# A change to a kernel

A Trainium2 kernel in raw Bass. Each change is traced through the code before it is run; then its result is given, and at the end why.

## The inputs

From the reference program:

~~~python
D_MODEL = 1024
BATCH = 1
SEQ = 512
DEPTH = 2
N_EVEN = (DEPTH + 1) // 2
N_ODD = DEPTH // 2
M_WIDTH = D_MODEL // 2
M_HEADS = 4
M_HEAD_DIM = M_WIDTH // M_HEADS
M_CONV = 4
QKV_BLOCK = 4
M_CHUNK = 64
S_WIDTH = D_MODEL // 2
S_GROUP = 16
S_GROUPS = S_WIDTH // S_GROUP
S_STATE = 64
DT_MIN = 1e-3
DT_MAX = 1e-1
IN_EVEN = 2 * M_WIDTH + S_WIDTH
MIX_EVEN = M_WIDTH + S_WIDTH
H_EXPAND = 128
H_HEADS = D_MODEL // H_EXPAND
H_WIDTH = H_HEADS * H_EXPAND
H_CHUNK = 64
IN_ODD = 4 * H_WIDTH
D_FF = -(-8 * D_MODEL // (3 * 256)) * 256
EPS = 1e-6
GRID_W = 64
CHUNK = 128
Q_BLOCK = 128
N_HEADS = 8
N_KV_HEADS = 2
HEAD_DIM = 64
GQA_GROUP = N_HEADS // N_KV_HEADS
ATTN_WIDTH = N_HEADS * HEAD_DIM
KV_WIDTH = N_KV_HEADS * HEAD_DIM
SG_HEADS = 8
SG_HEAD_DIM = 64
SG_WIDTH = SG_HEADS * SG_HEAD_DIM
MIX_WIDTH = ATTN_WIDTH + SG_WIDTH
IN_WIDTH = ATTN_WIDTH + 2 * KV_WIDTH + 2 * SG_WIDTH
D_FF_2 = 2816
CONV_W = 3
ROPE_THETA = 10000.0
_drawn_inputs = setup_inputs
def setup_inputs(seed=0):
    out = dict(first_inputs(seed))
    for name, value in second_inputs(seed + 1).items():
        if name != "x":
            out[name + "_2"] = value
    return out
def setup_inputs(seed=0):
    import zlib
    import numpy as np
    out = dict(_drawn_inputs(seed))
    spreads = {}
    factors = {'ab_conv_b': 3.871,
     'ab_a_re': 8.0,
     'ab_b_glu': 8.0,
     'c_lb_raw': 7.497,
     'q_norm_g_2': 7.096,
     'k_norm_g_2': 7.112,
     'sg_norm_g_2': 6.507,
     'sg_b_2': 3.343,
     'conv_b_2': 5.971}
    for name, (base, spread) in spreads.items():
        noise = np.random.default_rng([zlib.crc32(name.encode()), seed]).standard_normal(out[name].shape)
        drawn = base * np.exp(spread * noise) if base else spread * noise
        out[name] = __import__('jax').numpy.asarray(drawn.astype(out[name].dtype))
    for name, factor in factors.items():
        out[name] = (out[name] * factor).astype(out[name].dtype)
    return out
~~~

## The kernel

This version passes the check below. Parts that the changes do not touch are left out, as marked.

~~~python
from contextlib import ExitStack, contextmanager
import numpy as np
import concourse.bass as bass
from concourse import mybir
F32 = mybir.dt.float32
F32R = mybir.dt.float32r
ALU = mybir.AluOpType
ACT = mybir.ActivationFunctionType
AX = mybir.AxisListType
P = 128
SEQ = 512
D = 1024
KD = D // P
TT = SEQ // P
D_FF = 2816
KF = D_FF // P
# ... lines 17 to 23 stand in the diff
BY_VECTOR = tuple(u for u in range(UNITS) if u % 5 in (1, 3))
AB_ORDER = (0, 1, 2, 3, 8, 9, 10, 11, 4, 5, 6, 7)
PARTNERS = (4, 0, 1, 2, 3)
# ... lines 27 to 43 left out
GROUPS, GW, STATE = 32, 16, 64
# ... lines 45 to 48 left out
HEAD = 64
# ... lines 50 to 57 left out
def plan_rows():
    at = 0
    for name, count in (("norm", 64), ("attn_norm", 16), ("ffn_norm", 16), ("conv_w", 16), ("conv_b", 4),
                        ("mh_gain", 4), ("skip", 4), ("s5_d", 4),
                        ("b_glu", 4), ("lb_raw", 16), ("c_gain", 8), ("attn_gain", 8), ("sg_gain", 8),
# ... lines 63 to 97 left out
class Count:
    def __init__(self):
        self.seen, self.shift = {}, {}
    def __call__(self, sem, by=1):
        self.seen[sem.name] = self.seen.get(sem.name, 0) + by
        return self.now(sem)
    def now(self, sem):
        value = self.seen.get(sem.name, 0)
        return value if sem.name not in self.shift else self.shift[sem.name] + value
    @contextmanager
    def loop(self, eng, times, per):
        before = dict(self.seen)
# ... lines 110 to 118 left out
def program(nc, a):
    ctx = ExitStack()
    with ctx:
# ... lines 122 to 129 left out
        def sem(name):
            return ctx.enter_context(nc.semaphore(name))
# ... lines 132 to 144 left out
        shifted, ident, ones = lead[:, 0:2 * P], lead[:, P:2 * P], lead[:, 2 * P:3 * P]
# ... lines 146 to 159 left out
        small = place("small", [P, 256])
# ... lines 161 to 164 left out
        def m(name, shape, kb, dt=F32):
            assert M0 + 1024 * kb + 4 * int(np.prod(shape[1:])) <= M1, name
            return place(name, shape, dt, at=M0 + int(1024 * kb))
# ... lines 168 to 201 left out
        s5_v = place("s5_v", [P, 16, GROUPS])
# ... lines 203 to 226 left out
        value_mean = small[:, 48:48 + TT]
        den_col, var_col, dev_col, scale_col, square_col = (
            small[:, 64 + 16 * v:80 + 16 * v].rearrange("p (h t) -> p h t", h=M_HEADS) for v in range(5))
        gate_sum = small[:, 152:152 + 96].rearrange("p (m g) -> p m g", m=12)
# ... lines 231 to 257 left out
        mixed = m("mixed", [P, SEQ], 44)
# ... lines 259 to 263 left out
        prob = tmp
        prob_t = [m("prob_t0", [P, TT, SEQ], 64), m("prob_t1", [P, TT, SEQ], 26),
                  hm("prob_t2", [P, TT, SEQ], 0), hm("prob_t3", [P, TT, SEQ], 16)]
        qk_sq = m("qk_sq", [P, 5, SEQ], 72)
        oa_parts = m("oa_parts", [P, 4, 2, SEQ], 72, F32R)
# ... lines 269 to 279 stand in the diff
        head_dev = small[:, 64:64 + 40]
        head_scale = small[:, 152:152 + 40]
        gate_dev = small[:, 104:104 + 32]
# ... lines 283 to 289 stand in the diff
        us_dram = nc.dram_tensor("us_dram", [4 * P, STEP, CH], F32, kind="Internal").ap()
        ys_dram = nc.dram_tensor("ys_dram", [4 * P, STEP, CH], F32, kind="Internal").ap()
        bank_free = [sem(f"bank{b}_free") for b in range(8)]
# ... lines 293 to 306 left out
        inv_ready, scale_ready, pool_step, pool_part = (sem(k) for k in ("inv_ready", "scale_ready", "pool_step", "pool_part"))
# ... lines 308 to 319 left out
        qk_squared, qk_in, qk_summed, qk_rooted, qk_inverted, qk_spread, k_turned, q_turned = (
            sem(f"qk_{k}") for k in ("squared", "in", "summed", "rooted", "inverted", "spread", "k", "q"))
# ... lines 322 to 324 left out
            sem(k) for k in ("vv_in", "sgw_turned", "sgw_copied", "vv_turned", "vv_copied", "vv_summed", "vv_rooted",
                             "vv_normal", "gate_mixed", "gated_ready"))
# ... lines 327 to 335 stand in the diff
            sem(f"lstm_{k}") for k in ("soft_ready", "tops_ready", "stab_ready", "low_row", "column_out", "top_out",
                                       "diag_ready", "weight_ready", "scored", "weighed"))
# ... lines 338 to 342 left out
        out_turned, out_ready, out_copied, out_stored = (sem(f"out_{k}") for k in ("turned", "ready", "copied", "stored"))
# ... lines 344 to 347 left out
        parts = [["ab_in", "ab_glu", "ab_out"], ["ffn1", "ffn2"], ["c_in", "c_out"], ["ffn1", "ffn2"],
# ... lines 349 to 352 left out
        N_SLABS = sum(SIZE[s] for part in parts for s in part)
        def col(name, i=0):
            c = ROWS[name] + i
            return par[:, c:c + 1]
# ... lines 357 to 366 left out
        def load_twice(queue, landed, src, first):
            r, b = first % P, first // P
            for h in range(2):
                queue.dma_start(rows[r:r + src.shape[0], b, HEAD * h:HEAD * h + HEAD], src).then_inc(landed, 16)
# ... lines 371 to 373 left out
        def _(sp):
# ... lines 375 to 399 left out
            def pairs(w, v, at):
# ... lines 401 to 455 left out
            def ffn(i):
                pairs(a["ffn_w1"][i], a["ffn_w3"][i], 0)
# ... lines 458 to 463 left out
            def conv_ffn(i):
                pairs(a["w_up_2"][i], a["w_up_2"][i], D_FF)
# ... lines 466 to 476 left out
        def _(pool):
            n = Count()
            load_rows(pool, gains_in, a["norm_g"].rearrange("l j (k p) -> (l j k) p", p=P), ROWS["norm"])
            def add_squares(sq, ring=KD):
                n(sq_ready, 1)
                for k in range(1, KD - 1):
                    pool.wait_ge(sq_ready, n(sq_ready))
                    if k > 1:
                        pool.wait_ge(pool_step, n(pool_step))
# ... lines 486 to 507 stand in the diff
                pool.wait_ge(top_ready, n(top_ready))
                nc.gpsimd.tensor_scalar(shift[:, c:c + 1], top_score[:, c:c + 1], -1.0, head_scale[:, k:k + 1],
                                        ALU.mult, ALU.mult).then_inc(max_ready, 1)
            pool.wait_ge(raw_full[RING - 1], 16)
            for key, name in (("attn_norm_g_2", "attn_norm"), ("ffn_norm_g_2", "ffn_norm"), ("ab_conv_b", "conv_b"),
                              ("ab_mh_gain", "mh_gain"), ("ab_skip", "skip"), ("ab_d", "s5_d"), ("ab_b_glu", "b_glu"),
                              ("c_lb_raw", "lb_raw"), ("c_g_gain", "c_gain"), ("attn_out_g_2", "attn_gain"),
# ... lines 515 to 544 left out
            for i in range(2):
# ... lines 546 to 550 left out
                for h in range(8):
                    pool.dma_start(sgb[HEAD * (h % 2):HEAD * (h % 2) + HEAD, h // 2],
                                   a["sg_b_2"][i, h].partition_broadcast(HEAD)).then_inc(late_in, 16)
                pool.wait_ge(qk_in, i + 1)
                for place_, j in enumerate(PARTNERS):
                    moved = qk_moved[place_ % 2]
                    if place_ >= 2:
                        pool.wait_ge(moved, n.now(moved))
                    if place_ == 4:
                        pool.wait_ge(q_roped, 4 * i + 1)
                    for r in range(8):
                        to, at_ = (P // 8) * r, (P // 8) * (r ^ 1)
# ... lines 563 to 579 stand in the diff
            n = Count()
            at = {"slab": 0, "bank": 0}
            def take(b):
                pe.wait_ge(bank_free[b], n(bank_free[b]))
                return bank[b]
            def product(hi, lo, slabs, tiles, last=None, halfway=None, turn_at=KD // 2, each=None):
                for _ in range(tiles):
                    out = take(at["bank"] % RING)
                    kt = 0
                    for many in slabs:
                        s = at["slab"] % RING
                        pe.wait_ge(lo_done, n(lo_done))
                        for k in range(many):
                            if last and kt == sum(slabs) - 1:
                                pe.wait_ge(*last)
# ... lines 595 to 608 left out
            def products(hi, lo, slabs, tiles, last=None):
                times = tiles // RING
                per = [(lo_done, RING * len(slabs))] + [(bank_free[b], 1) for b in range(RING)]
                if times == 1:
                    product(hi, lo, slabs, RING, last)
                    return
                with n.loop(pe, times, per):
                    product(hi, lo, slabs, RING, last)
                at["slab"] += (times - 1) * RING * len(slabs)
                at["bank"] += (times - 1) * RING
            def spin(out, times):
                for _ in range(times):
                    nc.tensor.matmul(out[:, 0:P], ident, ident, start=True, stop=True)
# ... lines 622 to 684 left out
            for t in range(TT + 1):
# ... lines 686 to 691 left out
                if t == 1:
                    pe.wait_ge(gains_in, 16 * row_dmas[gains_in])
                    nc.tensor.transpose(take(7)[:, 0:GAINS], rows[0:GAINS, 0], ident[0:GAINS, 0:GAINS]).then_inc(gains_turned, 1)
# ... lines 695 to 717 left out
            def turn_rows():
# ... lines 719 to 721 left out
                for b in range(ROW_BLOCKS):
                    r, c = block_rows(b), P * (b % 4)
                    nc.tensor.transpose(outs[b // 4][:, c:c + r], rows[0:r, b], ident[0:r, 0:r]).then_inc(par_turned, 1)
            def project():
# ... lines 726 to 729 left out
                nc.tensor.transpose(take(3)[:, 0:2 * GROUPS], s5_rows[:], ident[0:2 * GROUPS, 0:2 * GROUPS]).then_inc(s5_rows_turned, 1)
# ... lines 731 to 852 left out
            def tops(h):
                out = take(TOP_BANKS[h])
                nc.tensor.matmul(out[:], ident[0:M_HEADS, h:h + 1].to_broadcast([M_HEADS, P]), rowv[:, 3], start=True, stop=True).then_inc(top_out, 1)
# ... lines 856 to 1011 left out
            def gated(i):
# ... lines 1013 to 1058 left out
                def mix(j):
# ... lines 1060 to 1063 left out
                    for t in range(TT):
                        for hh in range(2):
                            mm = nc.tensor.matmul(out[HEAD * hh:HEAD * hh + HEAD, t * P:(t + 1) * P],
                                                  vv_tok[:, t, (2 * j + hh) * HEAD:(2 * j + hh + 1) * HEAD],
                                                  sgw_t[:, 2 * j + hh], start=True, stop=True)
# ... lines 1069 to 1076 left out
                def values(j, t):
                    b = VALUE_BANKS[i][j % 2]
# ... lines 1079 to 1082 left out
                    q = slice(t * P, (t + 1) * P)
                    for s in range(TT):
                        for h in (2 * j, 2 * j + 1):
                            r = HEAD * (h % 2)
                            mm = nc.tensor.matmul(out[r:r + HEAD, q], v_tok[:, s, HEAD * (h // 4):HEAD * (h // 4) + HEAD],
                                                  prob_t[h % 4][:, s, q], start=(s == 0), stop=(s == TT - 1))
                    if t == TT - 1:
                        mm.then_inc(head_done, 1)
                def turn_values():
                    out = take(5)
                    pe.wait_ge(v_in, n(v_in))
# ... lines 1094 to 1117 stand in the diff
                    if u == 1:
                        turn_values()
                    j, piece = (u - TT - 1) // (2 * TT), (u - TT - 1) % (2 * TT)
                    if j == 3:
                        values(3, piece)
                    elif j >= 0 and piece % 2:
# ... lines 1124 to 1132 stand in the diff
                first = at["bank"]
                def half(out, s, k0, k, hi, lo):
                    for w, v in ((w_hi, hi), (w_lo, hi), (w_hi, lo)):
# ... lines 1136 to 1141 left out
                for k in range(4):
                    pe.wait_ge(ua_split, n(ua_split))
# ... lines 1144 to 1148 left out
                pe.wait_ge(ua_summed, n(ua_summed))
                pe.wait_ge(oa_summed, n(oa_summed))
                for v, term in enumerate((ua_sum, oa_sum)):
# ... lines 1152 to 1155 left out
                for k in range(4):
                    pe.wait_ge(oa_split, n(oa_split))
                    for out, s in zip(outs, slots):
                        mm = half(out, s, 0, k, oa_hi, oa_lo)
                        if k == 3:
                            mm.then_inc(slab_done, 1)
                    if k == 1:
                        spreads = take(7), take((first + GROUP) % RING)
                        pe.wait_ge(inv_ready, n(inv_ready))
                        for v, out in enumerate(spreads):
                            for t in range(TT):
                                mm = nc.tensor.transpose(out[:, t * P:(t + 1) * P],
                                                         part_inv[:, TT * v + t:TT * v + t + 1].to_broadcast([P, P]), ident)
# ... lines 1169 to 1188 left out
            pe.wait_ge(x_ready, KD * (1 + len(parts)))
# ... lines 1190 to 1196 left out
        def _(act):
            n = Count()
            at = {"split": 0, "bank": 0}
            def split():
                if at["split"] < N_SLABS:
                    s = at["split"] % RING
                    act.wait_ge(raw_full[s], n(raw_full[s], 16))
                    nc.scalar.activation(w_hi[:, s], w_raw[:, s], ACT.Copy).then_inc(hi_done, 1)
# ... lines 1205 to 1223 left out
            def keep(k):
                act.wait_ge(x_raw_turned, k + 1)
                nc.scalar.activation(x[:, k], bank[k][:], ACT.Copy).then_inc(x_ready, 1)
                act.drain().then_inc(bank_free[k], 1)
            def high_of_normal(k):
                act.wait_ge(x_hat_turned, k + 1)
                nc.scalar.activation(h_hi[:, k], bank[4 + k % 4][:], ACT.Copy, scale=col("norm", k)).then_inc(h_high, 1)
# ... lines 1231 to 1237 left out
            def leave(y, sq, slabs, gain):
                first = at["bank"]
                load_root()
                for k in range(KD):
# ... lines 1242 to 1245 left out
                    nc.scalar.activation(sq[:, k], bank[b][:], ACT.Square).then_inc(sq_ready, 1)
                    if k < KD - 1:
                        split()
                    nc.scalar.activation(y[:, k], bank[b][:], ACT.Copy, scale=col("norm", gain + k)).then_inc(bank_free[b], 1)
# ... lines 1250 to 1256 left out
            def project():
                v = [s5_v[:, i] for i in range(16)]
                def main_in(t):
                    slab()
                    b = turned_bank()
                    nc.scalar.activation(xm[:, t], bank[b][:], ACT.Copy).then_inc(bank_free[b], 1)
# ... lines 1263 to 1302 left out
                for i in range(GROUPS // 4):
                    act.wait_ge(prep["pe_to_scalar"], n(prep["pe_to_scalar"]))
                    nc.scalar.activation(s5_in[:, 4 * i:4 * i + 4], bank[4 + i % 4][:].rearrange("p (g w) -> p g w", g=4),
                                         ACT.Copy).then_inc(bank_free[4 + i % 4], 1)
# ... lines 1307 to 1313 left out
                for j in range(STEP):
                    act.wait_ge(prep["pe_to_scalar"], n(prep["pe_to_scalar"]))
                    nc.scalar.activation(s5_conv[:, :, j], bank[5 + j % 3][:].rearrange("p (g w) -> p g w", g=GROUPS),
                                         ACT.Copy).then_inc(bank_free[5 + j % 3], 1)
# ... lines 1318 to 1327 left out
            def s5_core():
                for i in range(4):
                    act.wait_ge(s5["pe_to_scalar"], n(s5["pe_to_scalar"]))
                    nc.scalar.activation(s5_state[:, i], bank[4 + i][:].rearrange("p (g c) -> p g c", g=8),
                                         ACT.Copy).then_inc(s5["scalar_to_pe"], 1)
                for t in (2, 3):
                    gate_in(t)
                for i in range(4):
                    act.wait_ge(s5["pe_to_scalar"], n(s5["pe_to_scalar"]))
                    nc.scalar.activation(ys_step[:, 8 * i:8 * i + 8], bank[i][:].rearrange("p (g c) -> p g c", g=8),
                                         ACT.Copy).then_inc(bank_free[i], 1)
                act.drain().then_inc(ys_ready, 1)
            def lstm_gates():
# ... lines 1341 to 1347 left out
                nc.scalar.activation(r[3], r[2], ACT.Exp, scale=-1.0).then_inc(scalar_step, 1)
# ... lines 1349 to 1352 left out
            def s5_gelu():
# ... lines 1354 to 1360 left out
                for k in range(4):
# ... lines 1362 to 1364 left out
                    nc.scalar.activation(h_hi[:, k], ys[:, k], ACT.Copy).then_inc(mix_high, 1)
            def s5_glu():
                def gated_high(t):
                    act.wait_ge(mix_in, n(mix_in))
                    nc.scalar.activation(h_hi[:, 4 + t], gated_ys[:, t], ACT.Copy).then_inc(mix_high, 1)
                nc.scalar.activation(warm[:], eps[:], ACT.Sigmoid)
                for t in range(4):
                    b = GLU_BANKS[t]
                    act.wait_ge(slab_done, n(slab_done))
                    nc.scalar.activation(gate[:, t], bank[b][:], ACT.Sigmoid, bias=col("b_glu", t)).then_inc(bank_free[b], 1)
# ... lines 1375 to 1379 left out
            def lstm_heads():
# ... lines 1381 to 1406 left out
                def high(h):
                    act.wait_ge(mix_in, n(mix_in))
                    nc.scalar.activation(h_hi[:, h], lstm_v[:, h % 2], ACT.Copy).then_inc(mix_high, 1)
# ... lines 1410 to 1412 left out
                nc.scalar.activation(rowv[:, 5], rowv[:, 4], ACT.Exp, scale=-1.0).then_inc(low_row, 1)
# ... lines 1414 to 1418 left out
                for k in range(2):
                    nc.scalar.activation(xc[:, k], xc[:, k], ACT.Copy, scale=col("skip", k)).then_inc(skip_ready, 1)
                root(0)
                for k in range(2, 4):
                    nc.scalar.activation(xc[:, k], xc[:, k], ACT.Copy, scale=col("skip", k)).then_inc(skip_ready, 1)
# ... lines 1424 to 1447 left out
            def enter(gain):
                for k in range(KD):
                    act.wait_ge(x_ready, n(x_ready))
                    nc.scalar.activation(h_hi[:, k], x[:, k], ACT.Copy, scale=col(gain[0], gain[1] + k)).then_inc(h_high, 1)
                    nc.scalar.activation(sq_in[:, k], x[:, k], ACT.Square).then_inc(sq_ready, 1)
# ... lines 1453 to 1464 left out
            def c():
# ... lines 1466 to 1473 left out
                def turn(gemm, mixer):
                    if gemm:
                        sigmoid(0)
                    if mixer:
                        act.wait_ge(hgrn["pe_to_scalar"], n(hgrn["pe_to_scalar"]))
                        nc.scalar.activation(c_it[:].rearrange("p t w -> p (t w)"), bank[4][:], ACT.Copy).then_inc(bank_free[4], 1)
                        act.wait_ge(hgrn["pe_to_scalar"], n(hgrn["pe_to_scalar"]))
                        nc.scalar.activation(c_kt[:].rearrange("p t w -> p (t w)"), bank[7][:], ACT.Copy).then_inc(bank_free[7], 1)
# ... lines 1482 to 1485 left out
                    if mixer:
                        act.wait_ge(hgrn["pe_to_scalar"], n(hgrn["pe_to_scalar"]))
                        nc.scalar.activation(c_o[:], bank[5][:], ACT.Square).then_inc(hgrn["scalar_to_pe"], 1)
                    if gemm:
# ... lines 1490 to 1494 left out
                        nc.scalar.activation(tmp[:, 1], c_d[:], ACT.Exp, scale=-1.0).then_inc(hgrn["scalar_to_vector"], 1)
                        slab()
                    if mixer:
                        act.wait_ge(hgrn["pe_to_scalar"], n(hgrn["pe_to_scalar"]))
                        nc.scalar.activation(tmp[:, 2], bank[6][:], ACT.Ln, bias=eps[:, 0:1], scale=1.0 / P).then_inc(scalar_step, 1)
                        act.wait_ge(scalar_step, n(scalar_step))
                        nc.scalar.activation(tmp[:, 2], tmp[:, 2], ACT.Exp, scale=-0.5).then_inc(hgrn["scalar_to_vector"], 1)
# ... lines 1502 to 1510 left out
            def gated(i):
                if i == 0:
                    enter(("attn_norm", 0))
                for t in IN_ORDER:
# ... lines 1515 to 1524 left out
                    if t < 5:
                        nc.scalar.activation(qk_sq[:, t], bank[b][:], ACT.Square).then_inc(qk_squared, 1)
                        nc.scalar.activation(qa[:, t], bank[b][:], ACT.Copy, scale=col("q_norm" if t < 4 else "k_norm", i))\
# ... lines 1528 to 1533 left out
                    for j in {12: (0, 1), 13: (2,), 6: (3,)}.get(t, ()):
                        act.wait_ge(q_roped, n(q_roped))
                        for hh in range(2):
                            r = slice(HEAD * hh, HEAD * hh + HEAD)
                            nc.scalar.activation(q_parts[r, 2 * j + hh], qa[r, j], ACT.Copy).then_inc(q_high, 1)
                    if t == 13:
                        act.drain().then_inc(vv_in, 1)
                    if t == 6:
                        for v in range(2):
                            act.wait_ge(sgw_turned, n(sgw_turned))
                            nc.scalar.activation(sgw_t[:, 4 * v:4 * v + 4].rearrange("p h w -> p (h w)"), bank[6 + v][:],
                                                 ACT.Copy).then_inc(bank_free[6 + v], 1)
                        act.drain().then_inc(sgw_copied, 1)
                    if t == 7:
                        for v in range(TT):
                            act.wait_ge(vv_turned, n(vv_turned))
                            nc.scalar.activation(prob_t[0][:, v], bank[4 + v][:], ACT.Square)
                            nc.scalar.activation(vv_tok[:, v], bank[4 + v][:], ACT.Copy).then_inc(bank_free[4 + v], 1)
                        act.drain().then_inc(vv_copied, 1)
                    if t == 9:
                        act.wait_ge(vv_summed, n(vv_summed))
                        nc.scalar.activation(gate_dev, gate_dev, ACT.Sqrt, bias=eps[:, 0:1], scale=1.0 / HEAD).then_inc(vv_rooted, 1)
                def exps(u):
                    c = 2 * (5 * (u % TT) + u // TT // 2) + u // TT % 2
                    if u >= 4:
                        act.wait_ge(prob_turned, UNITS * i + u - 3)
                    act.wait_ge(max_ready, n(max_ready))
                    at_ = u % (4 * TT)
                    b = SCORE_BANKS[i][u % 3]
                    nc.scalar.activation(prob[:, u % 4], bank[b][:], ACT.Exp, bias=shift[:, u % 4:u % 4 + 1],
                                         scale=head_scale[:, c:c + 1], accum_out=total[:, at_:at_ + 1]).then_inc(exp_ready, 1)
                    if u >= UNITS - LOOK:
                        act.drain().then_inc(bank_free[b], 1)
                def gated_high(j):
# ... lines 1568 to 1575 stand in the diff
                for u in range(UNITS):
                    if u + 2 < UNITS:
                        exps(u + 2)
                    h, t = u // TT, u % TT
                    if u not in BY_VECTOR:
                        act.wait_ge(prob_turned, UNITS * i + u + 1)
                        nc.scalar.activation(prob_t[h % 4][:, :, t * P:(t + 1) * P],
                                             bank[6 + u % 2][:].rearrange("p (s w) -> p s w", s=TT),
                                             ACT.Copy).then_inc(bank_free[6 + u % 2], 1)
                        act.drain().then_inc(copied_by_scalar, 1)
                    if u == 1:
                        act.wait_ge(v_turned, n(v_turned))
                        nc.scalar.activation(v_tok[:].rearrange("p t w -> p (t w)"), bank[5][:], ACT.Copy).then_inc(bank_free[5], 1)
# ... lines 1589 to 1596 stand in the diff
                nc.scalar.activation(part_dev, bank[7][:, 0:2 * TT], ACT.Sqrt, bias=eps[:, 0:1], scale=1.0 / (4 * P))\
                    .then_inc(std_ready, 1)
                stay(1, ("ffn_norm", 8 * i), sq_w)
            def stay(slabs, gain, sq, ring=KD):
                if slabs > 1:
                    load_root()
                for k in range(KD):
# ... lines 1604 to 1607 left out
                    nc.scalar.activation(h_hi[:, k], x[:, k], ACT.Copy, scale=col(gain[0], gain[1] + k)).then_inc(h_high, 1)
                    if k >= ring:
                        act.wait_ge(pool_step, n.now(pool_step) + max(1, k - ring))
                    nc.scalar.activation(sq[:, k % ring], x[:, k], ACT.Square).then_inc(sq_ready, 1)
                at["bank"] += KD
                deviation()
            def conv_ffn(i):
                first = at["bank"]
                base = i * 8 * KF
                def body(j):
                    for p in range(2):
                        for v in range(2):
# ... lines 1620 to 1622 left out
                            nc.scalar.activation(tmp[:, 2 * p + v], bank[(first + 2 * p + v) % RING][:], ACT.Identity,
                                                 scale=col_at("up_conv", k + 2 * KF), bias=col_at("up_conv", k + 6 * KF))\
# ... lines 1625 to 1631 left out
                else:
                    def last(_):
                        for _ in range(RING * 3):
                            slab()
                    turns(2, RING * 3, last)
                    at["bank"] += KD
            for v, key in enumerate(("ab_a_re", "ab_a_im")):
                for h in range(2):
                    act.dma_start(s5_rows[GROUPS * v:GROUPS * v + GROUPS, HEAD * h:HEAD * h + HEAD], a[key][0]).then_inc(s5_rows_in, 16)
# ... lines 1641 to 1643 left out
            for t in range(TT):
                act.wait_ge(x_in[t], 16)
                nc.scalar.activation(x_sq[:], x_tok[:, t], ACT.Square, accum_out=x_ssq[:, t:t + 1]).then_inc(scalar_step, 1)
# ... lines 1647 to 1663 left out
            for t in range(TT):
                b = 5 + 2 * t % 4
                act.wait_ge(out_turned, n(out_turned, 2))
                nc.scalar.activation(out_tok[:, t, 512:1024], bank[b][:], ACT.Copy).then_inc(bank_free[b], 1)
                act.drain().then_inc(out_copied, 1)
        @block.vector
        def _(dve):
            n = Count()
            at = {"split": 0, "bank": 0}
            def split():
                if at["split"] < N_SLABS:
                    s = at["split"] % RING
                    dve.wait_ge(hi_done, n(hi_done))
                    nc.vector.tensor_tensor(w_lo[:, s], w_raw[:, s], w_hi[:, s].bitcast(F32), ALU.subtract).then_inc(lo_done, 1)
# ... lines 1678 to 1689 left out
            def step(ins):
                ins.then_inc(vector_step, 1)
                n(vector_step)
            def settle(s=vector_step):
                dve.wait_ge(s, n.now(s))
            def own(ins, s):
                ins.then_inc(s, 1)
                n(s)
            def flag(s):
                dve.drain().then_inc(s, 1)
# ... lines 1700 to 1708 left out
            def inverse():
                dve.wait_ge(std_ready, n(std_ready))
                nc.vector.reciprocal(inv[:], dev[:]).then_inc(inv_ready, 1)
# ... lines 1712 to 1763 left out
            def s5_prepare():
# ... lines 1765 to 1838 left out
                for m_ in (1, 2, 4):
                    def last(t):
# ... lines 1841 to 2019 left out
            def lstm_heads():
# ... lines 2021 to 2063 left out
                def scale(h):
# ... lines 2065 to 2071 left out
                def head_out(h):
                    v, b = lstm_v[:, h % 2], TURN_BANKS[h]
                    dve.wait_ge(head_turned, n(head_turned))
                    dve.wait_ge(skip_ready, h + 1)
                    stt(v, bank[b][:], col("mh_gain", h), xc[:, h], ALU.mult, ALU.add)
                    flag(bank_free[b])
                    own(nc.vector.tensor_tensor(v, v, zs[:, h], ALU.mult), mix_in)
                def head_low(h):
                    dve.wait_ge(mix_high, n(mix_high))
                    own(nc.vector.tensor_tensor(h_lo[:, h], lstm_v[:, h % 2], h_hi[:, h].bitcast(F32), ALU.subtract), h_ready)
# ... lines 2082 to 2163 left out
            def ffn(i):
                first = at["bank"]
                def body(j, before=None):
                    for p in range(2):
# ... lines 2168 to 2171 left out
                        dve.wait_ge(slab_done, n.now(slab_done))
# ... lines 2173 to 2176 left out
                        dve.wait_ge(slab_done, n.now(slab_done))
# ... lines 2178 to 2194 left out
            def c():
# ... lines 2196 to 2201 left out
                def scale_bank(t):
                    dve.wait_ge(slab_done, n.now(slab_done))
                    own(nc.vector.tensor_tensor(bank_of[t][:], bank_of[t][:], inv_all, ALU.mult), bank_scaled)
                def turn(gemm, mixer, before=None):
# ... lines 2206 to 2237 left out
                    if gemm is not None:
# ... lines 2239 to 2261 left out
                        dve.wait_ge(slab_done, n.now(slab_done))
# ... lines 2263 to 2289 left out
            def gated(i):
# ... lines 2291 to 2297 left out
                def low_of_q(j):
                    dve.wait_ge(q_high, n(q_high, 2))
# ... lines 2300 to 2312 left out
                for place_, j in enumerate(PARTNERS):
# ... lines 2314 to 2323 left out
                    if j == 1:
# ... lines 2325 to 2327 left out
                        own(nc.vector.tensor_tensor(qa[:, 4], qa[:, 4], bank[4][:], ALU.mult), k_turned)
# ... lines 2329 to 2344 left out
                for t in range(TT):
                    step(nc.vector.tensor_reduce(gate_dev[:, 8 * t:8 * t + 8], prob_t[0][:, t].rearrange("p (h d) -> p h d", h=8),
# ... lines 2347 to 2350 left out
                def gate_inverse():
                    dve.wait_ge(vv_rooted, n(vv_rooted))
                    settle()
                    step(nc.vector.reciprocal(gate_dev, gate_dev))
                def gate_normal(t):
                    settle()
                    tt(vv_tok[:, t].rearrange("p (h d) -> p h d", h=8), vv_tok[:, t].rearrange("p (h d) -> p h d", h=8),
                       gate_dev[:, 8 * t:8 * t + 8].unsqueeze(2).to_broadcast([P, 8, HEAD]), ALU.mult)
                    if t == TT - 1:
                        flag(vv_normal)
                def last_tile():
                    dve.wait_ge(slab_done, n(slab_done))
                    b = at["bank"] % RING
                    own(nc.vector.tensor_tensor(va[:], bank[b][:], inv_all, ALU.mult), v_in)
                    flag(bank_free[b])
                    at["bank"] += 1
                def maxima(u):
# ... lines 2368 to 2393 stand in the diff
                                                       ALU.mult, ALU.subtract), ua_split)
                for u in range(LOOK):
                    maxima(u)
                gate_inverse()
                gate_normal(0)
                last_tile()
                for u in range(UNITS):
                    if u in BY_VECTOR:
                        h, t = u // TT, u % TT
                        dve.wait_ge(prob_turned, UNITS * i + u + 1)
                        own(nc.vector.tensor_copy(prob_t[h % 4][:, :, t * P:(t + 1) * P],
                                                  bank[6 + u % 2][:].rearrange("p (s w) -> p s w", s=TT)), copied_by_vector)
                        flag(bank_free[6 + u % 2])
                    if u + LOOK < UNITS:
                        maxima(u + LOOK)
                    if u + 1 < TT:
# ... lines 2410 to 2417 stand in the diff
                        stt(mixed[:].rearrange("p (c w) -> p c w", c=TT), bank[5][:].rearrange("p (c w) -> p c w", c=TT),
                            col("sg_norm", 4 * i + j), sgb[:, j].unsqueeze(1).to_broadcast([P, TT, P]), ALU.mult, ALU.add)
                        settle()
                        flag(bank_free[5])
# ... lines 2422 to 2438 stand in the diff
                spare = (first + GROUP) % RING
                dve.wait_ge(std_ready, n(std_ready))
                nc.vector.reciprocal(part_inv, part_dev).then_inc(inv_ready, 1)
                flag(bank_free[7])
                dve.wait_ge(scale_ready, n(scale_ready))
                step(nc.vector.tensor_copy(inv_ua[:], bank[7][:]))
                step(nc.vector.tensor_copy(inv_oa[:], bank[spare][:]))
# ... lines 2446 to 2450 left out
                for k in range(KD):
# ... lines 2452 to 2461 left out
                    own(nc.vector.tensor_tensor(x[:, k], x[:, k], t0, ALU.add), x_ready)
# ... lines 2463 to 2469 left out
            def add_result(slabs, gain):
# ... lines 2471 to 2473 left out
                for k in range(KD):
# ... lines 2475 to 2477 left out
                    own(nc.vector.tensor_tensor(x[:, k], x[:, k], bank[b][:], ALU.add), x_ready)
# ... lines 2479 to 2487 left out
            def conv_ffn(i):
                first = at["bank"]
                base = i * 8 * KF
                def body(j, before=None):
                    for p in range(2):
                        for v in range(2):
# ... lines 2494 to 2499 left out
                            dve.wait_ge(slab_done, n.now(slab_done))
# ... lines 2501 to 2506 left out
                            ins = nc.vector.scalar_tensor_tensor(c_[:, 0:SEQ - 1], bank[b][:, 1:SEQ],
                                                                 col_at("up_conv", k + 4 * KF), c_[:, 0:SEQ - 1], ALU.mult, ALU.add)
                            if v == 0:
                                ins.then_inc(dve_for_act, 1)
# ... lines 2511 to 2586 left out
~~~

## The check

Each version is built for the chip and then run in the instruction-level simulator with its race detector on. The run must end, and the outputs must be finite and agree with the reference within bounds. A version can fail by a data race, a semaphore race, a deadlock, NaN or inf, wrong values, a read of memory that it has not written, or a refusal by the build. The simulator fills memory that was never written with NaN and refuses most reads of bytes that still belong to an earlier tile.

## Change 1, to the kernel above

~~~diff
--- before.py
+++ after.py
@@ -17,7 +17,7 @@
 EPS = 1e-6
 UNITS = 8 * TT
 MIX_AT = (4, 6, 8, 10)
-SHARE_AT = (12, 20, 28)
+HEAD_AT = (12, 20, 28)
 SCORE_BANKS = ((2, 3, 4), (0, 1, 4))
 VALUE_BANKS = ((0, 1), (2, 3))
 LOOK = 3
@@ -269,11 +269,11 @@
         oa_hi, oa_lo = oa_parts[:, :, 0], oa_parts[:, :, 1]
         ua_hi = m("ua_hi", [P, 4, SEQ], 0, F32R)
         ua_lo = m("ua_lo", [P, 4, SEQ], 8, F32R)
-        oa = m("oa", [P, SEQ], 16)
+        oa_sq = m("oa_sq", [P, SEQ], 16)
+        diag = s5_v[:].rearrange("p v g -> p (v g)").rearrange("p (b q) -> p b q", b=4)
         ua_sum = sq_sum
         oa_sum = m("oa_sum", [P, SEQ], 46)
         part_sq = m("part_sq", [P, SEQ], 54)
-        share_all = mixed
         inv_ua = m("inv_ua", [P, SEQ], 48)
         inv_oa = m("inv_oa", [P, SEQ], 50)
         sq_w = m("sq_w", [P, KD, SEQ], 18)
@@ -283,7 +283,6 @@
         top_score = small[:, 136:140]
         shift = small[:, 140:144]
         total = small[:, 192:208]
-        share = small[:, 208:224]
         part_dev = small[:, 224:232]
         part_inv = small[:, 232:240]
         bank = [ctx.enter_context(nc.psum_tensor(f"bank{b}", [P, 512], F32)) for b in range(8)]
@@ -327,9 +326,9 @@
         score_ready, top_ready, max_ready, exp_ready, prob_turned, head_done = (
             sem(k) for k in ("score_ready", "top_ready", "max_ready", "exp_ready", "prob_turned", "head_done"))
         copied_by_scalar, copied_by_vector = sem("prob_copied_by_scalar"), sem("prob_copied_by_vector")
-        q_roped, q_high, share_ready, share_spread = (sem(k) for k in ("q_roped", "q_high", "share_ready", "share_spread"))
-        ua_high, ua_split, ua_summed, oa_ready, oa_high, oa_split, oa_squared, oa_summed = (
-            sem(k) for k in ("ua_high", "ua_split", "ua_summed", "oa_ready", "oa_high", "oa_split", "oa_squared", "oa_summed"))
+        q_roped, q_high, diag_made, oa_added = (sem(k) for k in ("q_roped", "q_high", "diag_made", "oa_added"))
+        ua_high, ua_split, ua_summed, oa_high, oa_split, oa_squared, oa_summed = (
+            sem(k) for k in ("ua_high", "ua_split", "ua_summed", "oa_high", "oa_split", "oa_squared", "oa_summed"))
         laid_out, conv_done, xc_ready, value_out, gates_out, proj_out, proj_in = (
             sem(f"lstm_{k}") for k in ("laid_out", "conv_done", "xc_ready", "value_out", "gates_out", "proj_out", "proj_in"))
         soft_ready, tops_ready, stab_ready, low_row, column_out, top_out, diag_ready, weight_ready, scored, weighed = (
@@ -486,22 +485,32 @@
                     nc.gpsimd.tensor_tensor(sq_sum[:], sq[:, 0] if k == 1 else sq_sum[:], sq[:, k % ring], ALU.add)\
                         .then_inc(pool_step if k < KD - 2 else sum_ready, 1)
                 n(sq_ready, 1)
-            def add_parts(ready, parts, total, summed, squared=None):
+            def add_parts(ready, parts, total, summed):
                 for j, part in enumerate(parts):
                     pool.wait_ge(ready, n(ready))
                     square = total if j == 0 else part_sq
                     ins = nc.gpsimd.tensor_tensor(square[:], part, part, ALU.mult)
-                    done = squared or pool_part
-                    ins.then_inc(done, 1)
-                    n(done)
+                    ins.then_inc(pool_part, 1)
+                    n(pool_part)
                     if j:
-                        pool.wait_ge(done, n.now(done))
+                        pool.wait_ge(pool_part, n.now(pool_part))
                         last = nc.gpsimd.tensor_tensor(total[:], total[:], part_sq[:], ALU.add)
                         if j == len(parts) - 1:
                             last.then_inc(summed, 1)
                         else:
                             last.then_inc(pool_part, 1)
                             pool.wait_ge(pool_part, n(pool_part))
+                    yield
+            def share_diagonal(u):
+                pool.wait_ge(exp_ready, n(exp_ready))
+                at_ = u % (4 * TT)
+                nc.gpsimd.tensor_scalar(diag[:, u % 4], ident, total[:, at_:at_ + 1], None, ALU.divide).then_inc(diag_made, 1)
+            def add_heads():
+                for j in range(4):
+                    pool.wait_ge(oa_squared, n(oa_squared))
+                    if j:
+                        last = nc.gpsimd.tensor_tensor(oa_sum[:], oa_sum[:], oa_sq[:], ALU.add)
+                        last.then_inc(oa_summed if j == 3 else oa_added, 1)
                     yield
             def negated_top(u):
                 c, k = u % 4, 2 * (5 * (u % TT) + u // TT // 2) + u // TT % 2
@@ -563,17 +572,21 @@
                         pool.dma_start(tmp[to:to + P // 8, place_ % 4], qa[at_:at_ + P // 8, j]).then_inc(moved, 16)
                     n(moved, 16 * 8)
                 gates = add_parts(gated_ready, [ua[:, j] for j in range(4)], ua_sum, ua_summed)
-                pairs = add_parts(oa_ready, [oa[:]] * 4, oa_sum, oa_summed, oa_squared)
+                heads = add_heads()
                 for u in range(LOOK):
                     negated_top(u)
+                for u in range(2):
+                    share_diagonal(u)
                 for u in range(UNITS):
+                    if u + 2 < UNITS:
+                        share_diagonal(u + 2)
                     if u + LOOK < UNITS:
                         negated_top(u + LOOK)
                     if u - 1 in MIX_AT:
                         next(gates)
-                    if u - 2 in SHARE_AT:
-                        next(pairs)
-                next(pairs)
+                    if u - 1 in HEAD_AT:
+                        next(heads)
+                next(heads)
                 add_squares(sq_w)
         @block.tensor
         def _(pe):
@@ -1094,24 +1107,16 @@
                     for t in range(TT):
                         mm = nc.tensor.transpose(out[:, t * P:(t + 1) * P], va[:, t * P:(t + 1) * P], ident)
                     mm.then_inc(v_turned, 1)
-                def spread_share(j):
-                    out = take(5)
-                    pe.wait_ge(share_ready, n(share_ready))
-                    for t in range(TT):
-                        for hh in range(2):
-                            c = 8 * (j % 2) + TT * hh + t
-                            mm = nc.tensor.matmul(out[HEAD * hh:HEAD * hh + HEAD, t * P:(t + 1) * P],
-                                                  share[:, c:c + 1].to_broadcast([P, HEAD]), ident, start=True, stop=True)
-                    mm.then_inc(share_spread, 1)
                 pe.wait_ge(q_turned, n(q_turned))
                 for u in range(LOOK):
                     scores(u)
                 product(h_hi, h_lo, [KD], 1)
                 for u in range(UNITS):
                     out = take(6 + u % 2)
-                    pe.wait_ge(exp_ready, n(exp_ready))
+                    pe.wait_ge(diag_made, n(diag_made))
                     for s in range(TT):
-                        mm = nc.tensor.transpose(out[:, s * P:(s + 1) * P], prob[:, u % 4, s * P:(s + 1) * P], ident)
+                        mm = nc.tensor.matmul(out[:, s * P:(s + 1) * P], prob[:, u % 4, s * P:(s + 1) * P], diag[:, u % 4],
+                                              start=True, stop=True)
                     mm.then_inc(prob_turned, 1)
                     if u + LOOK < UNITS:
                         scores(u + LOOK)
@@ -1124,9 +1129,6 @@
                         values(j, piece // 2)
                     if u in MIX_AT:
                         mix(MIX_AT.index(u))
-                    if u in SHARE_AT:
-                        spread_share(SHARE_AT.index(u))
-                spread_share(3)
                 values(3, TT - 1)
                 merge()
             def merge():
@@ -1568,8 +1570,12 @@
                     act.wait_ge(gated_ready, n(gated_ready))
                     nc.scalar.activation(ua_hi[:, j], ua[:, j], ACT.Copy, scale=col("sg_gain", 4 * i + j)).then_inc(ua_high, 1)
                 def head_high(j):
-                    act.wait_ge(oa_ready, n(oa_ready))
-                    nc.scalar.activation(oa_hi[:, j], oa[:], ACT.Copy, scale=col("attn_gain", 4 * i + j)).then_inc(oa_high, 1)
+                    b = VALUE_BANKS[i][j % 2]
+                    act.wait_ge(head_done, n(head_done))
+                    nc.scalar.activation(oa_hi[:, j], bank[b][:], ACT.Copy, scale=col("attn_gain", 4 * i + j)).then_inc(oa_high, 1)
+                    if j > 1:
+                        act.wait_ge(oa_added, n(oa_added))
+                    nc.scalar.activation(oa_sq[:] if j else oa_sum[:], bank[b][:], ACT.Square).then_inc(oa_squared, 1)
                 exps(0)
                 slab()
                 exps(1)
@@ -1589,8 +1595,8 @@
                         act.drain().then_inc(v_copied, 1)
                     if u - 3 in MIX_AT:
                         gated_high(MIX_AT.index(u - 3))
-                    if u - 2 in SHARE_AT:
-                        head_high(SHARE_AT.index(u - 2))
+                    if u - 1 in HEAD_AT:
+                        head_high(HEAD_AT.index(u - 1))
                 load_root()
                 head_high(3)
                 act.wait_ge(stat_ready, n(stat_ready))
@@ -2368,26 +2374,13 @@
                     c = u % 4
                     dve.wait_ge(score_ready, n(score_ready))
                     own(nc.vector.tensor_reduce(top_score[:, c:c + 1], bank[SCORE_BANKS[i][u % 3]][:], AX.X, ALU.max), top_ready)
-                def shares(j):
-                    b = slice(8 * (j % 2), 8 * (j % 2) + 8)
-                    dve.wait_ge(exp_ready, UNITS * i + 2 * TT * (j + 1))
-                    own(nc.vector.reciprocal(share[:, b], total[:, b]), share_ready)
-                def keep_share(j):
-                    dve.wait_ge(share_spread, n(share_spread))
-                    step(nc.vector.tensor_copy(share_all[:], bank[5][:]))
-                    flag(bank_free[5])
-                def head_out(j):
-                    dve.wait_ge(head_done, n(head_done))
-                    if j:
-                        dve.wait_ge(oa_squared, n(oa_squared))
-                    settle()
-                    b = VALUE_BANKS[i][j % 2]
-                    own(nc.vector.tensor_tensor(oa[:], bank[b][:], share_all[:], ALU.mult), oa_ready)
-                    flag(bank_free[b])
                 def head_low(j):
                     dve.wait_ge(oa_high, n(oa_high))
-                    own(nc.vector.scalar_tensor_tensor(oa_lo[:, j], oa[:], col("attn_gain", 4 * i + j), oa_hi[:, j].bitcast(F32),
-                                                       ALU.mult, ALU.subtract), oa_split)
+                    b = VALUE_BANKS[i][j % 2]
+                    own(nc.vector.scalar_tensor_tensor(oa_lo[:, j], bank[b][:], col("attn_gain", 4 * i + j),
+                                                       oa_hi[:, j].bitcast(F32), ALU.mult, ALU.subtract), oa_split)
+                    dve.wait_ge(oa_squared, n(oa_squared))
+                    flag(bank_free[b])
                 def gated_low(j):
                     dve.wait_ge(ua_high, n(ua_high))
                     own(nc.vector.scalar_tensor_tensor(ua_lo[:, j], ua[:, j], col("sg_gain", 4 * i + j), ua_hi[:, j].bitcast(F32),
@@ -2410,8 +2403,6 @@
                         gate_normal(u + 1)
                     if u == MIX_AT[-1] + 6:
                         split()
-                    if u + 2 in SHARE_AT:
-                        shares(SHARE_AT.index(u + 2))
                     if u - 1 in MIX_AT:
                         j = MIX_AT.index(u - 1)
                         dve.wait_ge(gate_mixed, n(gate_mixed))
@@ -2422,17 +2413,9 @@
                         own(nc.vector.tensor_tensor(ua[:, j], ua[:, j], mixed[:], ALU.mult), gated_ready)
                     if u - 5 in MIX_AT:
                         gated_low(MIX_AT.index(u - 5))
-                    if u - 1 in SHARE_AT:
-                        keep_share(SHARE_AT.index(u - 1))
-                    if u - 2 in SHARE_AT:
-                        head_out(SHARE_AT.index(u - 2))
-                    if u - 3 in SHARE_AT:
-                        head_low(SHARE_AT.index(u - 3))
-                shares(3)
-                keep_share(3)
-                head_out(3)
+                    if u - 2 in HEAD_AT:
+                        head_low(HEAD_AT.index(u - 2))
                 head_low(3)
-                n(oa_squared)
                 add_merged(("ffn_norm", 8 * i))
             def add_merged(gain):
                 first = at["bank"]
~~~

### Trace

1. Hunks in order.
- `SHARE_AT` becomes `HEAD_AT`, same values (12, 20, 28).
- `oa` (2 KiB at offset 16) becomes `oa_sq`, same place and shape. `diag` is a view of `s5_v`. `share_all` and `share` go.
- Semaphores: `share_ready`, `share_spread` and `oa_ready` go; `diag_made` and `oa_added` come.
- Pool: `add_parts` loses `squared`; `share_diagonal` and `add_heads` are new; the unit loop changes.
- PE: `spread_share` (bank 5) goes; the transpose of `prob` becomes a matmul with `diag`, gated by `diag_made`.
- ACT: `head_high` reads the value bank twice (Copy, Square).
- DVE: `shares`, `keep_share` and `head_out` go; `head_low` reads the value bank itself and frees it.

2. Arithmetic. `s5_v` holds 16 x 32 = 512 fp32 per partition; `diag` is 4 x 128 = 512, so the view fits exactly. `matmul(out, prob_block, diag)` gives `prob_block.T @ diag`: row s, column q, scaled by 1/total[q]. That is the transpose with the softmax divisor applied, so `values` yields normalised heads and the later multiply by `share_all` is not missed. Each of the four matmuls has `start=True` on its own columns; by the Trainium skill's PSUM page that clears bits and not data, and nothing accumulates here.

3. `share_diagonal(u)`: Pool reads `ident` and `total[:, u % 16]`, both SBUF, and writes SBUF; legal memory for GpSimd. `total` is a sum of exponentials, so the divisor is positive. `diag[:, u % 4]` is written in full before PE reads it through `diag_made`. The Trainium skill does not say whether divide is open to GpSimd here; that remains a small unknown of the build.

4. Do the diagonals overwrite one in use? For u = 4, `exps(4)` waits `prob_turned >= 32*i + 1`, so unit 0's matmuls have read `diag[0]`; Pool then waits `exp_ready` 5 before writing slot 0. For u = 31, `exps(31)` waits 28 turned units, covering unit 27. `total` column 0 is rewritten by unit 16 after 13 units have turned, and each turned unit needed its own `diag_made`. All ordered.

5. PE dropped `pe.wait_ge(exp_ready, n(exp_ready))`. That wait covered both `prob` and the reuse of the score bank by `scores(u + LOOK)`. `diag_made` u follows Pool's wait for exp u, so both carry over transitively. The `shift` slot also holds: `negated_top(4)` follows `score_ready` for unit 4, issued after `diag_made` for unit 1, hence after exp 0.

6. Counts and cycles. Pool takes `exp_ready` for units 0, 1, then u + 2 for u = 0..29: 32 per layer, matching ACT and PE. At trip 0, Pool waits exp 2, which needs `negated_top(2)`, done in the prologue. At trip 13, Pool waits exp 15, which needs `negated_top(15)` (Pool trip 12) and 12 turned units; PE needs only earlier diagonals. No cycle appears.

7. Head timing. PE's `j, piece` formula gives j = 0 for u = 5..12, with `values(0, 3)` at u = 12, so `head_done` 1 comes at trip 12. The next two come at 20 and 28, and the last after the loop. ACT runs `head_high` at 13, 21, 29 and at the end. DVE frees the banks at 14, 22, 30 and at the end. `values(2, 0)` at PE trip 22 reuses head 0's bank after DVE trip 14; `values(3, 0)` at 29 reuses head 1's after 22. No stall.

8. Sum of squares. ACT writes `oa_sum` for j = 0 and `oa_sq` for j = 1, 2, 3. Pool's add for j = 2 reads the `oa_sum` of its own earlier add with no direct wait. Is it ordered? ACT's j = 2 Square waits `oa_added` 1, and Pool then waits that Square's `oa_squared`; the chain closes it, and closes reuse of `oa_sq` too. Each layer has two `oa_added` increments and two waits; four `oa_squared` increments, with four waits in Pool and four in DVE. `heads` gets three `next` calls plus one, for four yields.

9. Bank 5: the four takes by `spread_share` and the four frees by `keep_share` leave together, so the PE count stays even. The removed `settle()` served `share_all`, which is gone.

10. The value bank now has two readers. ACT: Copy from `bank[b]` with `.then_inc(oa_high, 1)`, then Square from the same `bank[b]` with `.then_inc(oa_squared, 1)`. DVE: `dve.wait_ge(oa_high, n(oa_high))`, then `scalar_tensor_tensor(oa_lo[:, j], bank[b][:], ...)`, and only then `dve.wait_ge(oa_squared, n(oa_squared))`. Does a line keep the DVE read apart from the Square? The `oa_squared` wait stands after the read and guards `flag(bank_free[b])` only. `oa_high` fires at the Copy's end, before the Square.

11. Last trip, j = 3, layer 0: bank `VALUE_BANKS[0][1]` = 1. After its loop DVE goes straight to `head_low(3)` and waits on `oa_high`. When the Copy ends, DVE may read bank 1, all 128 partitions and 512 columns. ACT waits `oa_added` 2, normally met at Pool trip 29, and starts its Square over the same bytes. The two full-bank reads have no order and are likely to overlap. At j = 0, DVE reaches `head_low` only at trip 14 behind `maxima(17)`, so overlap there is less likely, though nothing orders it either.

12. Is a pair of reads a fault? Both leave the bytes alone, so no value dependency is broken. The Trainium skill's PSUM page, however, counts ScalarE-read against VectorE-read on one bank and quadrant as `PSUM_COLLISION`, with wrong data for the readers. The printed parts of the older code kept to one reader at a time: old `head_out` alone read the bank into `oa`, and `maxima` and `exps` are ordered through `max_ready`.

13. Weighing. The arithmetic, counts, slot reuse and Pool chains close. The one open place is ACT's Square beside DVE's `head_low` on a value bank, a PSUM bank conflict that no printed line orders. If the detector lets reads share a bank, this version should pass; otherwise it should fail there first. The forecast is the bank conflict, with real doubt over read-against-read detection.

Verdict before the run: it fails with a data race (chance of passing: 43 in 100).

### Result

The version was refused by the build.

~~~text
AssertionError: tensor_scalar on nc.gpsimd: op0=divide and op1=bypass must each be one of bypass, add, subtract, mult, max, min, is_equal, is_gt, is_ge, is_le, is_lt, the Pool engine's TENSOR_SCALAR op set (neuron-cc: NCC_IXCG966 "Instruction engine check failed (Pool)"; a bit-vector op pair is a Vector-engine-only form there, NCC_IBIR766). not_equal and the bit-vector ops run on nc.vector.tensor_scalar; divide, pow, mod and abs_max on neither engine's tensor_scalar
  line 2567, in kernel: program(nc, aps)
  line 475, in program: @block.gpsimd
  line 579, in _: share_diagonal(u)
  line 507, in share_diagonal: nc.gpsimd.tensor_scalar(diag[:, u % 4], ident, total[:, at_:at_ + 1], None, ALU.divide).then_inc(diag_made, 1)
~~~

## Trying a fix

The build stops at `nc.gpsimd.tensor_scalar(diag[:, u % 4], ident, total[:, at_:at_ + 1], None, ALU.divide)`. Divide is outside Pool's listed op set, and the message says that the vector engine's `tensor_scalar` lacks it too. `share_diagonal`, added by the change, brought it in; no other printed `tensor_scalar` divides. Step 3 left this form as an unknown. A repair can invert the total first and let Pool multiply, which is in the set. The reciprocal on DVE was the older form, and it can run in place: ACT rewrites a `total` column only 16 units later, behind `prob_turned`. Pool then waits for `share_ready` in place of `exp_ready`. Step 10 also found the Square and the `head_low` read unordered on one value bank, so the `oa_squared` wait moves before that read.

~~~diff
--- before.py
+++ after.py
@@ -327,5 +327,6 @@
             sem(k) for k in ("score_ready", "top_ready", "max_ready", "exp_ready", "prob_turned", "head_done"))
         copied_by_scalar, copied_by_vector = sem("prob_copied_by_scalar"), sem("prob_copied_by_vector")
-        q_roped, q_high, diag_made, oa_added = (sem(k) for k in ("q_roped", "q_high", "diag_made", "oa_added"))
+        q_roped, q_high, share_ready, diag_made, oa_added = (
+            sem(k) for k in ("q_roped", "q_high", "share_ready", "diag_made", "oa_added"))
         ua_high, ua_split, ua_summed, oa_high, oa_split, oa_squared, oa_summed = (
             sem(k) for k in ("ua_high", "ua_split", "ua_summed", "oa_high", "oa_split", "oa_squared", "oa_summed"))
@@ -503,7 +504,7 @@
                     yield
             def share_diagonal(u):
-                pool.wait_ge(exp_ready, n(exp_ready))
+                pool.wait_ge(share_ready, n(share_ready))
                 at_ = u % (4 * TT)
-                nc.gpsimd.tensor_scalar(diag[:, u % 4], ident, total[:, at_:at_ + 1], None, ALU.divide).then_inc(diag_made, 1)
+                nc.gpsimd.tensor_scalar(diag[:, u % 4], ident, total[:, at_:at_ + 1], None, ALU.mult).then_inc(diag_made, 1)
             def add_heads():
                 for j in range(4):
@@ -2375,10 +2376,14 @@
                     dve.wait_ge(score_ready, n(score_ready))
                     own(nc.vector.tensor_reduce(top_score[:, c:c + 1], bank[SCORE_BANKS[i][u % 3]][:], AX.X, ALU.max), top_ready)
+                def invert_total(u):
+                    at_ = u % (4 * TT)
+                    dve.wait_ge(exp_ready, UNITS * i + u + 1)
+                    own(nc.vector.reciprocal(total[:, at_:at_ + 1], total[:, at_:at_ + 1]), share_ready)
                 def head_low(j):
                     dve.wait_ge(oa_high, n(oa_high))
+                    dve.wait_ge(oa_squared, n(oa_squared))
                     b = VALUE_BANKS[i][j % 2]
                     own(nc.vector.scalar_tensor_tensor(oa_lo[:, j], bank[b][:], col("attn_gain", 4 * i + j),
                                                        oa_hi[:, j].bitcast(F32), ALU.mult, ALU.subtract), oa_split)
-                    dve.wait_ge(oa_squared, n(oa_squared))
                     flag(bank_free[b])
                 def gated_low(j):
@@ -2391,4 +2396,6 @@
                 gate_normal(0)
                 last_tile()
+                for u in range(2):
+                    invert_total(u)
                 for u in range(UNITS):
                     if u in BY_VECTOR:
@@ -2400,4 +2407,6 @@
                     if u + LOOK < UNITS:
                         maxima(u + LOOK)
+                    if u + 2 < UNITS:
+                        invert_total(u + 2)
                     if u + 1 < TT:
                         gate_normal(u + 1)
~~~

Pool now multiplies, and `share_ready` gets 32 increments and 32 waits per layer. DVE trip u inverts unit u + 2, whose exponential needs only `maxima(u + 2)` from trip u - 1 and turned units up to u - 2, so no cycle appears. Reuse of `prob`, `diag`, `shift` and the score banks carries over through `exp_ready`, `share_ready` and `diag_made`. The risks are a left-out wait in ACT's `slab()`, another use of `s5_v` or a fault hidden by the refusal; they look modest. Chance of passing: 80 in 100.

The patched version passed the check.

The pass confirms that reciprocal and multiply replace the refused op. It does not test the moved `oa_squared` wait alone, and the patched version was not run on a chip. The wait gives up the overlap of Square and `head_low` read. The forecast's "turned units up to u - 2" is short: ACT's own copy may wait for unit u - 1.

## Why change 1 failed

An ALU op must be in the op set that the engine has for that instruction, here Pool's `tensor_scalar`, whatever memory its operands lie in. The rule comes from the build's message, and it is applied while the program is traced, before any order of events exists. Before the change, `shares` formed 1/total with `nc.vector.reciprocal` and PE spread it, so no printed Pool line divided.

The trace in hindsight. Step 3 reached the deciding line and checked operand memory, but left the op itself as a small unknown, and step 13 then called the bank conflict "the one open place". The printed code gave a warning: the removed `shares` used `nc.vector.reciprocal`, and the Pool `tensor_scalar` in `negated_top` uses `ALU.mult` twice. That does not prove the rule, but an op that no printed line gives to that engine deserved first rank, since a refusal comes before any schedule.

Steps 10 to 12 described something real in the failing version: nothing ordered DVE's `head_low` read of `bank[b]` against ACT's Square. The build stopped first, so no run shows whether the checker would report it. The patched version orders the pair, since `dve.wait_ge(oa_squared, n(oa_squared))` now stands before the read. The slot reuse in step 4 and the semaphore counts in steps 6 and 8 hold. Step 6's "12 turned units" for exp 15 is one short, since ACT's copy of unit 12 comes before `exps(15)` and waits for 13; PE needs only earlier diagonals for that unit too, so no cycle follows.

To carry over. When a change puts an ALU op into an engine's instruction where no printed line has it, as `ALU.divide` in a Pool `tensor_scalar`, check that op against the engine's op set for that instruction before tracing any order. If the removed code formed the same quantity by another instruction, such as `nc.vector.reciprocal`, treat an unconfirmed op as the leading risk.
